# Two-layer trunk: attention, convolution and indexed attention with gated merge

A Trainium2 kernel in Tile, and a series of changes to it. Each change is traced through the code, then its result is given.

The kernel runs two layers over 256 tokens of width 2048, forming projections, branch outputs, gates and the output projection on TensorE. The fp32 operands of the projections are split into a high and a low float32r part: `high` copies a weight block on ScalarE, `low` subtracts on VectorE, and three partial products are summed in PSUM. `run` walks a list of weight units, loading and converting some units ahead, while `seven` replaces eight block products by seven with a stored sum `V` and stored differences `R5`, `U1` and `U2`. Activations return to feature order through `turned`, whose later steps are stepped from `background` when `count[0]` reaches the number stored in `pending`. Buffers rotate by tag (`raw`, `wh`, `wl`, `t4`, `ev`, `s8`), and accesses are ordered as the code is traced, so a tile must be written earlier in the code than it is read.

## The inputs

The reference program's inputs, by name, type and shape:

~~~text
x: float32 [1, 256, 2048]
norm_w: float32 [2, 2048]
w_in: float32 [2, 2048, 18064]
conv_w: float32 [2, 31, 1, 1024]
conv_b: float32 [2, 1024]
conv_ln_w: float32 [2, 1024]
conv_ln_b: float32 [2, 1024]
w_a_out: float32 [2, 1024, 2048]
w_b_out: float32 [2, 1024, 2048]
w_c_out: float32 [2, 1024, 2048]
w_out: float32 [2, 2048, 2048]
final_norm_w: float32 [2048]
~~~

## The kernel

This version passes the check below. Parts that the changes do not touch are left out, as marked.

~~~python
from contextlib import ExitStack, contextmanager, nullcontext
from functools import partial
import concourse.bass as bass
import concourse.tile as tile
from concourse import mybir
from concourse._compat import with_exitstack
F32 = mybir.dt.float32
F32R = mybir.dt.float32r
AF = mybir.ActivationFunctionType
ALU = mybir.AluOpType
AX = mybir.AxisListType
P = 128
S = 256
NT = S // P
D = 2048
KD = D // P
CW = 1024
KC = CW // P
DEPTH = 2
NH = 8
NIH = 16
TOPK = 64
TAPS = 31
PRE = 2
LATER = 10
URGENT = 10 ** 6
PAD = TAPS - 1
EPS = 1e-6
NEG = -1e30
TAKEN = -3e38
SCALE = float(128 ** -0.5)
WI_SCALE = float(16 ** -0.5 * 128 ** -0.5)
O_QA, O_KA, O_VA, O_ZA = 0, 1024, 1280, 1536
O_QI, O_KI, O_WI = 2560, 4608, 4736
O_UA, O_UG, O_ZB = 4752, 5776, 6800
O_QC, O_KC, O_VC, O_ZC, O_G = 7824, 8848, 9872, 10896, 11920
P_CW, P_CB, P_LW, P_LB, P_END = 0, 248, 256, 264, 272
C_NW, C_ID, C_ONE, C_CB, C_SM, C_UP, C_COS, C_SIN, C_PR = (
    0, 32, 160, 288, 544, 672, 800, 1056, 1312)
C_END = C_PR + DEPTH * P_END
@with_exitstack
def trunk(ctx: ExitStack, tc: tile.TileContext, x, w_in, xt, w_a, w_b, w_c, w_out,
          fnw, consts, out):
    nc = tc.nc
    cp = ctx.enter_context(tc.tile_pool(name="consts", bufs=1))
    wp = ctx.enter_context(tc.tile_pool(name="weights", bufs=1))
    sp = ctx.enter_context(tc.tile_pool(name="slots", bufs=1))
    tp = ctx.enter_context(tc.tile_pool(name="temps", bufs=1))
    dp = ctx.enter_context(tc.tile_pool(name="scratch", bufs=1, space=bass.MemoryType.DRAM))
    ap = ctx.enter_context(tc.tile_pool(name="acc", bufs=2, space=bass.MemoryType.PSUM))
    mp = ctx.enter_context(tc.tile_pool(name="mm", bufs=2, space=bass.MemoryType.PSUM))
    cst = cp.tile([P, C_END], F32, name="cst")
    xin = x.rearrange("(t p) d -> p t d", p=P)
    first = [None]
    def queued():
        return tc.issue_after(first[0].ins) if first[0] is not None else nullcontext()
    x0n = cp.tile([P, C_ID + S], F32, name="x0n")
    idle = tp.tile([P, P], F32, tag="dg", bufs=1, name="idle")
    nc.vector.memset(idle, 0.0)
    eps = cp.tile([P, 1], F32, name="eps")
    nc.vector.memset(eps, EPS)
    ident = cst[:, C_ID:C_ID + P]
    upper = cst[:, C_UP:C_UP + P]
    ones = cst[:, C_ONE:C_ONE + P]
    upper_r, ones_r = (cp.tile([P, P], F32R, name=n) for n in ("upper_r", "ones_r"))
    def heads(a, n):
        return a.unsqueeze(1).to_broadcast([a.shape[0], n, a.shape[-1]])
    smask2 = heads(cst[:, C_SM:C_SM + P], 2)
    cos1, sin1 = cst[:, C_COS:C_COS + S], cst[:, C_SIN:C_SIN + S]
    cos2, sin2 = heads(cos1, 2), heads(sin1, 2)
    uid = [0]
    def nm(s):
        uid[0] += 1
        return f"{s}_{uid[0]}"
    def slot(dt=F32):
        return sp.tile([P, KC, S], dt, tag="s8", bufs=13, name=nm("s8"))
    def long_slot():
        return sp.tile([P, KC, S + PAD], F32, tag="yT", bufs=1, name=nm("long"))[:, :, :S]
    def big():
        return [slot(), slot()]
    def at(b, k):
        return b[k // KC][:, k % KC, :]
    def parts(n):
        return [slot(F32R).rearrange("p (k w) t -> p k w t", w=2) for _ in range(n // 4)]
    class Lazy(list):
        def __init__(self, n, make):
            super().__init__([None] * n)
            self.make = make
        def __getitem__(self, i):
            if super().__getitem__(i) is None:
                self[i] = self.make()
            return super().__getitem__(i)
    def part(b, i, k, n=1, ts=slice(0, S)):
        return b[k // 4][:, k % 4:k % 4 + n, i, ts]
    def hi(b, k, n=1, ts=slice(0, S)):
        return part(b, 0, k, n, ts)
    def lo(b, k, n=1, ts=slice(0, S)):
        return part(b, 1, k, n, ts)
    def split_at(b, k, n, src, ts=slice(0, S)):
        split(hi(b, k, n, ts), lo(b, k, n, ts), src)
    def mm_tile():
        return mp.tile([P, 1024], F32, tag="mm", name=nm("mm"))
    def acc_tile():
        return ap.tile([P, 2, 512], F32, tag="acc", name=nm("acc"))
    def t4():
        return tp.tile([P, 1024], F32, tag="t4", bufs=4, name=nm("t4"))
    def ev():
        return tp.tile([P, 512], F32, tag="ev", bufs=3, name=nm("ev"))
    def small(w=16, bufs=8):
        return tp.tile([P, w], F32, tag=f"sm{w}", bufs=bufs, name=nm("sm"))
# ... lines 111 to 113 left out
    def advance(e):
        try:
            e[1] = count[0] + next(e[0])
        except StopIteration:
            stages.remove(e)
    pending = []
    @contextmanager
    def behind():
        with tc.high_priority(), tc.issue_after(newest_parts[0].ins), tc.issue_after(newest_parts[1].ins):
            yield
    def step_on(e):
        with behind():
            try:
                e[0] = count[0] + next(e[1])
            except StopIteration:
                pending.remove(e)
    tails = []
    def run_tails(now):
        while tails and tails[0][0] <= now:
            with behind():
                tails.pop(0)[1]()
    def settle():
        while pending:
            step_on(pending[0])
        run_tails(count[0] + 99)
    def background(mm):
        run_tails(count[0])
        while pending and pending[0][0] <= count[0]:
            step_on(pending[0])
        for e in stages[:2]:
            if e[1] <= count[0]:
                with tc.issue_after(mm.ins):
                    advance(e)
                break
    def start(gen):
        stages.append([gen, 0])
    def finish():
        while stages:
            advance(stages[0])
    hold = [False]
    def drain(after):
        if hold[0]:
            return
        while waiting and waiting[0][0] <= 0:
            with tc.issue_after(after.ins):
                for f in waiting.pop(0)[1]:
                    f()
            break
        for it in waiting:
            it[0] -= 1
    def flush():
        with tc.issue_after(newest_parts[1].ins):
            while waiting:
                for f in waiting.pop(0)[1]:
                    f()
    newest = [None]
    newest_parts = [None, None]
    def load_unit(w, k0, kn, segs, dst=None):
        n = sum(c for _, c in segs)
        raw = wp.tile([P, kn, n], F32, tag="raw", bufs=4, name=nm("raw"))
        if dst is None:
            dst = (wp.tile([P, kn, n], F32R, tag=t, bufs=3, name=nm(t)) for t in ("wh", "wl"))
        count[0] += 1
        with tc.high_priority():
            o = 0
            for c0, c in segs:
                src = w[k0 * P:(k0 + kn) * P, c0:c0 + c].rearrange("(k p) c -> p k c", p=P)
                if count[0] == 1:
                    for k in range(kn):
                        nc.scalar.dma_start(raw[:, k, o:o + c], src[:, k, :])
                else:
                    with queued():
                        dma = nc.sync.dma_start(raw[:, :, o:o + c], src)
                    if count[0] <= 8:
                        first[0] = dma
                o += c
            if count[0] == 8:
                with queued():
                    first[0] = nc.sync.dma_start(cst, consts)
        return (raw, *dst)
    def high(u):
        with tc.high_priority():
            newest_parts[0] = nc.scalar.copy(u[1], u[0])
    def low(u):
        with tc.high_priority():
            newest_parts[1] = sub = nc.vector.tensor_sub(u[2], u[0], u[1].bitcast(F32))
        drain(sub)
    def unit(*args, **kw):
        u = load_unit(*args, **kw)
        high(u)
        low(u)
        return u[1:]
    def mult(o, lhsT, rhs, start, stop):
        newest[0] = nc.tensor.matmul(o, lhsT, rhs, start=start, stop=stop, skip_group_check=True)
        return newest[0]
    def chunk_T(w, c0, n, act, nk):
# ... lines 210 to 212 left out
        for k0 in range(0, nk, ku):
            wh, wl = unit(w, k0, ku, [(c0, n)])
            for k in range(ku):
                both = act[(k0 + k) // 4][:, (k0 + k) % 4]
                for f in range(nf):
                    mult(acc[:, f, :].rearrange("p (w t) -> p w t", w=2), wh[:, k, f * P:(f + 1) * P],
                         both, k0 + k == 0, False)
            for k in range(ku):
                for f in range(nf):
                    mm = mult(acc[:, f, :S], wl[:, k, f * P:(f + 1) * P], hi(act, k0 + k)[:, 0, :],
                              False, k0 + k == nk - 1)
            background(mm)
        return acc[:, :nf, :]
    def away(srcs, tmp, offset=None):
        n = len(srcs)
        k = srcs[0].shape[1]
        tmp = tmp.rearrange("p (t b k i) -> p t b k i", b=4, k=k, i=32)
        z = dp.tile([n, 4, 32, 4, k * 32], F32, tag=f"z{k}", bufs=4, name=nm("z"))
# ... lines 231 to 238 left out
    def back(z, y):
        nc.gpsimd.dma_start(y.rearrange("p (t a) k i -> p t (a k i)", a=4), z.rearrange("t b c a e -> (b c) t (a e)"))
    def turned(srcs, use, later=LATER, tmp=None, offset=None, least=None):
        n = len(srcs)
        if tmp is None:
            tmp = tp.tile([P, n * 512], F32, tag="zt", bufs=1, name=nm("zt"))
        c = srcs[0].shape[1]
        z = away([v.rearrange("p (k e) -> p k e", e=P) for v in srcs], tmp[:, :n * c], offset)
        def rest():
            y = tp.tile([P, n * 512], F32, tag="zy", bufs=1, name=nm("zy"))
            y = y[:, :n * c].rearrange("p (u k i) -> p u k i", u=n * 4, i=32)
            back(z, y)
            yield later - 2 if least is None else max(least, c0 + later - count[0])
            yield from use(y)
        c0 = count[0]
        pending.append([c0 + 2, rest()])
    def by_feature(y):
        return y.rearrange("p u k i -> p k u i")
    def blocks(v):
        return v.rearrange("p k (u i) -> p k u i", i=32)
    def chunk_F(w, c0, act, nk, use, later=LATER):
        turned(chunk_N(w, [(c0, 512)], act, nk), use, later)
    def total(acc, dst):
        with tc.high_priority():
            nt = acc.shape[2] // 2
            nc.scalar.copy(dst, acc[:, :, nt:])
            nc.vector.tensor_add(dst, acc[:, :, :nt], dst)
    def summed(acc):
        nf = acc.shape[1]
        v = ev()[:, :nf * acc.shape[2] // 2]
        v3 = v.rearrange("p (f t) -> p f t", f=nf)
        total(acc, v3)
        return v, v3
    def chunk_first(act, units, accs=None, ks=(0, KD)):
        acc = accs or token_accs()
        for k0 in range(*ks, 2):
            ks, between, *at = units(k0)
            order = [(n, u) for n in range(3) for u in ks]
            if between:
                order = [(n, u) for u in ks for n in range(2)] + [(2, u) for u in ks]
            for m, (n, (k, w_)) in enumerate(order):
                if between and m == (at or [len(ks)])[0]:
                    between()
                j, i = ((0, 0), (0, 1), (1, 0))[n]
# ... lines 283 to 288 left out
    def opens(acc):
        if any(acc is v for v in opened):
            return False
        opened.append(acc)
        return True
    def token_products(accs, n, w_, act, k0, ku, nk, ts, banks=False):
        for i, j in ((0, 0), (1, 0), (0, 1)):
            for t, acc in zip(ts, accs):
                for k in range(ku):
                    a = part(act, i, k0 + k, 1, slice(t * P, (t + 1) * P))[:, 0, :]
                    mm = mult(acc[:, :n], a, w_[j][:, k, :], opens(acc) if banks else k0 + k == 0 and i == 0 and j == 0,
                              k0 + k == nk - 1 and j == 1)
        return mm
    def token_accs():
        acc = acc_tile()
        return [acc[:, t, :] for t in range(NT)]
    def chunk_N(w, segs, act, nk, ku=2, accs=None, ks=None, banks=False):
        n = sum(c for _, c in segs)
        if accs is None:
            accs = token_accs()
        for k0 in range(*(ks or (0, nk)), ku):
            background(token_products(accs, n, unit(w, k0, ku, segs), act, k0, ku, nk, range(NT), banks))
        return accs
    class Unit:
        size, before, now, after = 1, (), (), ()
        def __init__(self, load, products, more=None):
            self.load, self.products, self.more = load, products, more
    def plain(w, c0, act, k0, accs, nk, banks=False, ts=range(NT)):
        def products(u):
            return token_products(accs(), 512, u[1:], act, k0, 2, nk, ts, banks)
        def load():
            u = load_unit(w, k0, 2, [(c0, 512)])
            count[0] -= 1
            return u
        return Unit(load, products)
    def halves(tiles):
        return [v[:, i * 512:(i + 1) * 512] for v in tiles for i in range(2)]
    def quarters(v):
        v = v.rearrange("p (k a) t -> p k (a t)", a=2)
        return [v[:, i, :] for i in range(4)]
    def forms(v):
        (a11, a12), (a21, a22) = ([v[:, i * 4:i * 4 + 4, t * P:(t + 1) * P] for i in range(2)] for t in range(NT))
        nc.vector.tensor_sub(a22, a21, a22)
        nc.vector.tensor_sub(a21, a21, a11)
        nc.vector.tensor_sub(a11, a11, a22)
        nc.vector.tensor_sub(a12, a12, a11)
    def seven(w, c0, act, sums, banks, keep):
        X, Y, Z, W = banks
        grow = {}
        V, U2, U1, R5 = keep
        def block(b, h):
            k, n = (int(i) - 1 for i in b)
            k = k * 4 + h * 2
            return w[k * P:(k + 2) * P, c0 + n * 512:c0 + (n + 1) * 512].rearrange("(k p) c -> p k c", p=P)
        def fetch(g, b):
            grow[g] = slot().rearrange("p (k a) t -> p k (a t)", a=2)
            with tc.high_priority():
                for h in range(2):
                    nc.sync.dma_start(grow[g][:, h * 2:h * 2 + 2, :], block(b, h))
        def sub(h, g, add, a, k0, t, bank):
            ts, hs = slice(t * P, (t + 1) * P), slice(h * 2, h * 2 + 2)
            def load():
                if g not in grow:
                    u = load_unit(w, 4 + h * 2, 2, [(c0, 512)])
                    count[0] -= 1
                    return u
                return (grow[g][:, hs, :],
                        *(wp.tile([P, 2, 512], F32R, tag=v, bufs=3, name=nm(v)) for v in ("wh", "wl")))
            def more():
                with tc.high_priority():
                    nc.gpsimd.dma_start(grow[g][:, hs, :], block(add, h), accum_op=ALU.add)
            def products(u):
                for i, j in ((0, 0), (1, 0), (0, 1)):
                    for k in range(2):
                        mm = mult(bank, part(a, i, k0 + h * 2 + k, 1, ts)[:, 0, :], u[1 + j][:, k, :],
                                  opens(bank), False)
                return mm
            u = Unit(load, products, more if add else None)
            u.size = 0.5
            return u
        subs = [sub(h, *v) for v in (("all", "12", act, 0, 0, X), ("21", None, act, 4, 0, X),
                                     ("all", "22", sums, 4, 1, Z), ("two", "12", sums, 4, 0, Z),
                                     ("all", "21", sums, 0, 0, Y), ("two", None, sums, 0, 1, Y),
                                     ("all", None, act, 4, 1, W)) for h in range(2)]
        subs[1].now = [lambda: nc.scalar.copy(V, X)]
        subs[5].now = [lambda: nc.vector.tensor_sub(R5, Z, V)]
        subs[9].now = [lambda: nc.vector.tensor_sub(U1, Y, V)]
        subs[11].now = [lambda: nc.vector.tensor_sub(U2, V, Y)]
        return fetch, subs, {(0, 1): U2, (1, 0): U1, (1, 1): R5}
    def run(units, tasks):
        tasks = list(tasks)
        got = {}
        def ahead(n):
            if n + 4 < len(units):
                for f in units[n + 4].before:
                    f()
                got[n + 4] = units[n + 4].load()
            if 0 <= n + 2 < len(units):
                high(got[n + 2])
                low(got[n + 2])
                if units[n + 2].more:
                    units[n + 2].more()
        for n in range(-4, 0):
            ahead(n)
        for n, u in enumerate(units):
            ahead(n)
            count[0] += u.size
            run_tails(count[0])
            mm = u.products(got.pop(n))
            with tc.high_priority():
                for f in u.now:
                    f()
                for f in u.after:
                    tasks.insert(0, f)
                if u.size == 1 and tasks:
                    tasks.pop(0)()
            background(mm)
        with tc.high_priority():
            for f in tasks:
                f()
# ... lines 409 to 421 left out
    def warm_sqrt():
        d = small(1)
        tc.keep_in_program_order(nc.scalar.activation(d, eps, AF.Sqrt))
    def diag_cols(r):
        h, l = pair(S)
        with tc.high_priority(offset=URGENT):
            for t in range(NT):
# ... lines 429 to 432 left out
    def split(h, l, src):
        nc.scalar.copy(h, src)
        nc.vector.tensor_sub(l, src, h.bitcast(F32))
    def pair(n):
        return tuple(tp.tile([P, n], F32R, tag=t, bufs=1, name=nm(t)) for t in ("ph", "pl"))
    def rope_F(dst, y):
        k = y.shape[2]
        s = t4()[:, :k * S].rearrange("p (u k i) -> p u k i", k=k, i=32)
        nc.scalar.copy(s[0:64], y[64:128])
        nc.scalar.copy(s[64:128], y[0:64])
        yield 1
        c, d = (v.rearrange("p (u i) -> p u i", i=32).unsqueeze(2).to_broadcast([P, S // 32, k, 32])
                for v in (cos1, sin1))
        nc.vector.tensor_mul(y, y, c)
        nc.vector.tensor_mul(s, s, d)
        nc.vector.tensor_add(blocks(dst), by_feature(y), by_feature(s))
# ... lines 449 to 468 left out
    def sigmoid_of(y):
        sg = t4().rearrange("p (u k i) -> p u k i", k=4, i=32)
        nc.scalar.activation(sg, y, AF.Sigmoid)
        return sg
    def gate(c0, o, b, w, hx, done=None):
# ... lines 474 to 481 left out
        for k in range(0, KC, 4):
            chunk_F(w, c0 + k * P, hx, KD, partial(use, k), LATER + 2 if k else LATER - 1)
    def tap(yT, cv, pr, c, q):
        wq = pr[:, P_CW + c * TAPS + q:P_CW + c * TAPS + q + 1]
        o = cv[:, c, :]
        if q == 0:
            nc.vector.tensor_scalar(o, yT[:, c, 0:S], wq, pr[:, P_CB + c:P_CB + c + 1], op0=ALU.mult, op1=ALU.add)
        else:
            nc.vector.scalar_tensor_tensor(o, yT[:, c, q:q + S], wq, o, op0=ALU.mult, op1=ALU.add)
    def x_squares(xc, ssq, q, ts, offset=URGENT):
        n = xc[0].shape[-1]
        sq = ev()
        with tc.high_priority(offset=offset):
            for xt, t in zip(xc, ts):
                nc.scalar.activation(sq[:, :n], xt, AF.Square, accum_out=ssq[:, t, q:q + 1])
    def x_parts_F(xn, k, nw, y):
        xT, ux = xn
        xs = xT[k // KC][:, k % KC:k % KC + 4, :]
        nc.vector.tensor_mul(blocks(xs), by_feature(y), nw[:, k:k + 4].unsqueeze(2).unsqueeze(3).to_broadcast([P, 4, S // 32, 32]))
        late_split(ux, k, xs)
        yield 0
    def late_split(b, k, src):
        h = hi(b, k, 4)
        nc.scalar.copy(h, src)
        tails.append([count[0] + 1, partial(nc.vector.tensor_sub, lo(b, k, 4), src, h.bitcast(F32))])
    def ssq_total(ssq):
        s = small(2)[:, :ssq.shape[1]]
        with tc.high_priority(offset=URGENT):
            nc.vector.reduce_sum(s, ssq, axis=AX.X)
        return s
    x1 = dp.tile([NT, P, D], F32, name="x1")
    def next_x():
        return Lazy(KD // KC, slot), Lazy(KD // 4, lambda: parts(4)[0])
    xn = next_x()
    def load_x(k, n=2):
        with tc.high_priority(offset=URGENT), queued():
            first[0] = nc.sync.dma_start(xn[0][k // KC][:, k % KC:k % KC + n, :], xt[:, C_ID + k * S:C_ID + (k + n) * S].rearrange("p (k t) -> p k t", t=S))
# ... lines 519 to 522 left out
    for layer in range(DEPTH):
# ... lines 524 to 530 left out
        rb = tp.tile([P, S], F32, tag="rb", bufs=1, name=nm("rb"))
        seg = [[(O_UG, 512)], [(O_UA, 512)]]
        with tc.manual_schedule(engines={nc.vector.engine}), ExitStack() as order:
# ... lines 534 to 543 left out
            def low_x(i):
                k = i * 2
                xs = xT[k // KC][:, k % KC:k % KC + 2, :]
                nc.vector.tensor_sub(lo(hx, k, 2), xs, hi(hx, k, 2).bitcast(F32))
            def spread(dg):
                rps = mm_tile()
                with tc.high_priority(offset=URGENT), tc.issue_after(newest[0].ins):
                    for i, v in enumerate(dg):
                        nc.tensor.matmul(rps[:, :S], ones_r, v, start=i == 0, stop=i == 1)
                nc.scalar.copy(rb, rps[:, :S])
# ... lines 554 to 572 left out
            loaded, ready = [], []
            def load(n=1):
                for _ in range(n):
                    if todo:
                        loaded.append(load_unit(w, *todo.pop(0)))
# ... lines 578 to 584 left out
            def advance_units(k0):
                load()
                convert()
                return next_unit(k0), None
            def next_unit(k0):
                _, wh, wl = ready.pop(0)
                return [(k0 + k, (wh[:, k, :], wl[:, k, :])) for k in range(wh.shape[1])]
            state = {}
            def x_at(k):
                return xT[k // KC][:, k % KC, :] if layer or k else x0n[:, C_ID:]
            def x_high(k):
                for j in range(k, k + 2):
                    nc.scalar.activation(hi(ux, j)[:, 0, :], x_at(j), AF.Copy, scale=nw[:, j:j + 1])
            def x_low(k):
                for j in range(k, k + 2):
                    nc.vector.scalar_tensor_tensor(lo(ux, j)[:, 0, :], x_at(j), nw[:, j:j + 1],
                                                   hi(ux, j)[:, 0, :].bitcast(F32), op0=ALU.mult, op1=ALU.subtract)
# ... lines 602 to 619 left out
            def by_both(u):
                nc.scalar.copy(u[1][:, 0, :], u[0][:, 0, :])
                nc.vector.tensor_copy(u[1][:, 1, :], u[0][:, 1, :])
                low(u)
                ready.append(loaded.pop(0))
# ... lines 625 to 632 left out
            def total_square():
                ps = mm_tile()
                for t in range(NT):
                    nc.tensor.matmul(ps[:, t:t + 1], state["sum"][:, t * P:(t + 1) * P], ones[:, :1], start=True, stop=True)
                state["r"] = rsqrt_mean(ps[:, :NT], D)
                state["dg"] = diag_cols(state["r"])
# ... lines 639 to 658 left out
                    def between():
                        by_both(loaded[0])
                        load_x(6)
                        load()
# ... lines 663 to 676 left out
            def early(k0):
                step(2)
                load_x(8)
                load()
                return next_unit(k0), None
            def start_1(k0):
                if k0 == 6:
                    state["r"] = rsqrt_mean(ssq_total(ssq), D)
                    state["dg"] = diag_cols(state["r"])
                return advance_units(k0)
# ... lines 687 to 702 left out
            def last_x():
                with tc.high_priority():
                    for i in (2, 1):
                        low_x(KD // 2 - i - 1)
                        scale_x(KD // 2 - i)
                    low_x(KD // 2 - 1)
# ... lines 709 to 712 left out
        yT = sp.tile([P, KC, S + PAD], F32, tag="yT", bufs=1, name=nm("yT"))
        nc.vector.memset(yT[:, :, 0:PAD], 0.0)
        cv = slot()
        def taps(j, yT=yT, cv=cv, pr=pr):
            ops = []
            for c in range(j * 4, j * 4 + 4, 2):
                for q in range(TAPS):
                    for d in range(2):
                        ops.append(partial(tap, yT, cv, pr, c + d, q))
            while ops:
                n = 1 + (len(waiting) % 3 > 0)
                waiting.append([4, ops[:n]])
                ops = ops[n:]
        def use_u(j, y, yT=yT):
            nc.scalar.copy(blocks(yT[:, j * 4:j * 4 + 4, PAD:]), by_feature(y))
            taps(j)
            yield 0
        with tc.high_priority():
            for t in range(NT):
                nc.vector.scalar_tensor_tensor(sgs[t], ua[t], state["r"][:, t:t + 1], sgs[t], op0=ALU.mult, op1=ALU.mult)
        turned(sgs, partial(use_u, 0))
        g = chunk_N(w, [(O_UG + 4 * P, 512)], hx, KD)
        sgs = [ev() for _ in range(NT)]
# ... lines 736 to 739 left out
        with tc.high_priority():
            for t in range(NT):
                nc.vector.tensor_mul(sgs[t], a[t], sgs[t])
        turned(sgs, partial(use_u, 1))
        qi = [slot(F32R).rearrange("p a b -> p (a b)").rearrange("p (h t) -> p h t", t=P) for _ in range(2)]
        qi0 = slot().rearrange("p a b -> p (a b)")
# ... lines 746 to 749 left out
        def use_i(h, e, y, qi=qi, qi0=qi0, indexed=indexed):
            nt = S - TOPK
            nc.vector.tensor_add(y[:, 4:6], y[:, 4:6], y[:, 6:8])
            for c0, u in ((TOPK, slice(0, 4)), (0, slice(4, 6))):
                ec = blocks(e[:, :, c0:c0 + (u.stop - u.start) * 32])
                nc.vector.tensor_add(ec, ec, by_feature(y[:, u]))
            s = t4()[:, :4 * nt].rearrange("p (k t) -> p k t", k=4)
            nc.scalar.copy(s[0:64], e[64:128])
            nc.scalar.copy(s[64:128], e[0:64])
            yield 1
            for v, c in ((e, cos1), (s, sin1)):
                nc.vector.tensor_mul(v, v, heads(c[:, TOPK:], 4))
            nc.vector.tensor_add(qi0[:, h * TOPK:(h + 4) * TOPK].rearrange("p (k t) -> p k t", k=4), e[:, :, :TOPK],
                                 s[:, :, :TOPK])
            nc.vector.tensor_add(e[:, :, TOPK:], e[:, :, TOPK:], s[:, :, TOPK:])
            split(*(v[:, h:h + 4, :] for v in qi), e[:, :, TOPK:])
            indexed.append(h)
        hq = slot(F32R).rearrange("p a (b t) -> p (a b) t", t=P)
        for v in range(KD // 4):
            nc.scalar.copy(hq[:, v * 4:v * 4 + 4, :].rearrange("p k (w t) -> p k w t", w=2), hx[v][:, :, :, TOPK:P])
        kiT = sp.tile([P, 1, S], F32, tag="kiT", bufs=1, name=nm("kiT"))
        va = [sp.tile([P, NT, 2 * P], F32R, tag=v, bufs=1, name=nm(v)) for v in ("vah", "val")]
        wi = small(NIH, 2)
        wi2 = tp.tile([P, NIH // 2], F32, tag="wi2", bufs=1, name=nm("wi2"))
        def use_ki(y, ki=ki, kiT=kiT):
            yield from rope_F(kiT, y)
            split(*ki, kiT)
        def key_index_values():
            a = chunk_N(w, [(O_KI, P + NIH), (O_VA, 256)], hx, KD)
            turned([v[:, :P] for v in a], use_ki, LATER - 3)
            for t in range(NT):
                with tc.high_priority():
                    split(va[0][:, t, :], va[1][:, t, :], a[t][:, P + NIH:P + NIH + 256])
# ... lines 783 to 789 left out
        for h in range(0, NIH, 4):
# ... lines 791 to 794 left out
            for k0 in range(0, KD, 2):
                wh, wl = unit(w, k0, 2, [(O_QI + h * P, 512)])
                for k in range(2):
                    kk = k0 + k
                    for i in range(2):
                        mult(acc[:, 0, :], part(hx, i, kk, 1, slice(P, S))[:, 0, :], wh[:, k, :], kk + i == 0,
                             kk == KD - 1 and i == 1)
                    mult(acc[:, 1, :], hq[:, kk, :], wh[:, k, :], kk == 0, kk == KD - 1)
                for k in range(2):
                    kk = k0 + k
                    for f in range(4):
                        mm = mult(low_[:, f, :], wl[:, k, f * P:(f + 1) * P], hi(hx, kk)[:, 0, TOPK:],
                                  kk == 0 and f % 2 == 0, kk == KD - 1)
                background(mm)
            e = t4()[:, :4 * (S - TOPK)].rearrange("p (k t) -> p k t", k=4)
            with tc.high_priority():
                nc.scalar.copy(e, low_)
            turned([acc[:, 0, :], acc[:, 1, :]], partial(use_i, h, e), LATER + 1 if h < NIH - 4 else LATER - 2)
        kaT = sp.tile([P, 2, S], F32, tag="kaT", bufs=1, name=nm("kaT"))
        rope(chunk_T(w, O_KA, 256, hx, KD), kaT)
        qk = slot(F32R)
        split(qk[:, 0:2, :], qk[:, 2:4, :], kaT)
        bias = {}
        def choose(sc, bs, cb, rows):
            for _ in range(TOPK // 8):
                m8 = small(8)[rows, :]
                nc.vector.max(m8, sc)
                nc.vector.match_replace(sc, m8, sc, TAKEN)
            nc.vector.tensor_scalar(bs, sc, -2e38, NEG, op0=ALU.is_gt, op1=ALU.mult)
            nc.vector.tensor_tensor(bs, bs, cb, op=ALU.min)
        def index_first(qi0=qi0, kiT=kiT, wi2=wi2, bias=bias, indexed=indexed):
            while len(indexed) < NIH // 4:
                yield 1
            cb = cst[:, C_CB + P:C_CB + S]
            sc = tp.tile([P, S], F32, tag="sc", bufs=2, name=nm("sc"))[:, :P]
            bs = tp.tile([P, S], F32, tag="bias", bufs=2, name=nm("bias"))
# ... lines 831 to 850 left out
        def index(qi=qi, ki=ki, wi=wi, bias=bias, indexed=indexed):
# ... lines 852 to 854 left out
            sc = tp.tile([P, S], F32, tag="sc", bufs=2, name=nm("sc"))
            bs = tp.tile([P, S], F32, tag="bias", bufs=2, name=nm("bias"))
# ... lines 857 to 876 left out
        def use_a(h, y, qaT=qaT, roped=roped):
            yield from rope_F(qaT[:, h:h + 4, :], y)
            roped[h] = count[0]
# ... lines 880 to 883 left out
        def use_q(h, y, qcT=qcT):
            nc.scalar.mul(blocks(qcT[:, h:h + 4, :]), by_feature(y), SCALE)
            yield 0
# ... lines 887 to 952 left out
        def use_k(h, y, kcT=kcT):
            nc.scalar.copy(blocks(kcT[:, h:h + 4, :]), by_feature(y))
            yield 0
# ... lines 956 to 968 left out
        def diag(b):
            return (b[:, :512].rearrange("p (h t) -> p h t", h=2)[:, :, 0:P],
                    b[:, 512:768].rearrange("p (h t) -> p h t", h=2))
        stuck = []
        def stick(h0, stuck=stuck, qcT=qcT, kcT=kcT, vcr=vcr, diag=diag):
            kp = [sp.tile([P, NT, 2 * P], F32R, tag=v, bufs=1, name=nm(v)).rearrange("p a (b t) -> p (a b) t", t=P)
# ... lines 975 to 1024 left out
            vp = [sp.tile([P, NT, 2 * P], F32R, tag=v, bufs=1, name=nm(v)).rearrange("p a b -> p (a b)")
# ... lines 1026 to 1045 left out
        def sticks(stick=stick):
            for h0 in range(0, NH, 4):
                yield from stick(h0)
        start(sticks())
        def mean_parts(v):
            h, l = pair(S)
            nc.scalar.activation(h, v, AF.Copy, scale=1.0 / CW)
            nc.vector.scalar_tensor_tensor(l, v, 1.0 / CW, h.bitcast(F32), op0=ALU.mult, op1=ALU.subtract)
            return h, l
        def summed_parts(ps, vs):
            for i, v in enumerate(vs):
                nc.tensor.matmul(ps, ones_r, v, start=i == 0, stop=i == 1)
# ... lines 1058 to 1108 left out
        for b in (0, 2):
            gx = ga if b == 0 else gc
            for j in range(4):
# ... lines 1112 to 1117 left out
                if b == 2 and j == 3:
                    finish()
                    gb = parts(KC)
                    gate(O_ZB, cv, gb, w, hx)
                    hs, v = parts(KC), long_slot()
                    for i in (0, 4):
                        nc.vector.tensor_add(v[:, i:i + 4, :], hi(hx, i, 4).bitcast(F32), lo(hx, i, 4).bitcast(F32))
                    forms(v)
                    for i in (4, 0):
                        split_at(hs, i, 4, v[:, i:i + 4, :])
                g = chunk_N(w, [(O_G + b * D + j * 512, 512)], hx, KD)
                sg = [ev() for _ in range(NT)]
# ... lines 1130 to 1138 left out
        X, W, Z, Y = halves([mm_tile(), mm_tile()])
        og = O_G + D
        keep = halves([t4(), t4()])
        fetch, subs, extra = seven(w, og + 1024, hx, hs, (X, Y, Z, W), keep)
        units = []
        tasks = []
        for j in range(4):
# ... lines 1146 to 1159 left out
            def turn(j):
                turned([mg[j // 2][:, j % 2, t, :] for t in range(NT)], partial(use_m, j), LATER - 1 - (j == 3))
            def close(j, t, y, sg):
                merge(1, j, t, y[0], sg)
                if t == NT - 1:
                    turn(j)
            gs = [plain(w, og + j * 512, hx, k, partial(g.__getitem__, 0), KD, j > 1) for k in range(8 * (j > 1), KD, 2)]
            ys = [plain(w_b[layer], j * 512, gb, k, partial(y.__getitem__, 0), KC) for k in range(0, KC, 2)]
            gs[-1].now = [partial(gates, j, g, sg)]
            close = [partial(close, j, t, y, sg) for t in range(NT)]
            if j < 3:
                ys[-1].after = close[::-1]
            else:
                tasks = close
            units.append((gs, ys))
        (g0, y0), (g1, y1), (g2, y2), (g3, y3) = units
        units = g0 + y0 + g1 + y1 + g2 + y2 + g3 + y3
        for n, *b in ((0, "all", "11"), (8, "two", "22")):
            units[n].before = [partial(fetch, *b)]
        for n, u in enumerate(subs):
            units.insert(2 + n + 24 * n // 13, u)
        with tc.manual_schedule(engines={nc.vector.engine}):
            run(units, [])
        last = layer == DEPTH - 1
        warm_sqrt()
        if last:
            ssq = small(8).rearrange("p (t j) -> p t j", t=NT)
            xf = [slot(), slot()]
            xfr = [v.rearrange("p a b -> p (a b)") for v in xf]
# ... lines 1189 to 1191 left out
        else:
            ssq = small(8).rearrange("p (t j) -> p t j", t=NT)
            xn = next_x()
        nwn = cst[:, C_NW + (DEPTH - 1) * KD:C_NW + DEPTH * KD]
        def residual(c0, n):
            xc = t4()[:, :NT * n].rearrange("p (t d) -> p t d", t=NT)
            with tc.high_priority():
                if layer == 0:
                    nc.sync.dma_start(xc, xin[:, :, c0:c0 + n])
                else:
                    nc.sync.dma_start(xc, x1[:, :, c0:c0 + n].rearrange("t p d -> p t d"))
            return xc
        def emit_x(xc, accs, q, c0, ts):
            n = xc.shape[-1]
            with tc.high_priority(offset=URGENT):
                for a_, t in zip(accs, ts):
                    nc.vector.tensor_add(xc[:, t, :], a_, xc[:, t, :])
            sq = ev()
            for t in ts:
                with tc.high_priority(offset=URGENT):
                    nc.scalar.activation(sq[:, :n], xc[:, t, :], AF.Square, accum_out=ssq[:, t, q:q + 1])
                nc.vector.tensor_mul(xfr[t][:, c0:c0 + n], xc[:, t, :], fwr[:, c0:c0 + n])
        wo = w_out[layer]
        p0 = 0 if last else 2
        X, W, Z, Y = [v[:, i * 512:(i + 1) * 512] for v in (mm_tile(), mm_tile()) for i in range(2)]
        acc = {p0: [X, W], p0 + 1: [Z, Y]}
        xcs = {}
        def accs(q):
            if q not in acc:
                acc[q] = [acc_tile().rearrange("p t c -> p (t c)")[:, :512] for _ in range(NT)] if q == 3 else token_accs()
            return acc[q]
        def ask(q):
            xcs[q] = residual(q * 512, 512)
        def arrive(q):
            xc = xcs[q]
            for t in range(NT):
                nc.vector.tensor_add(xc[:, t, :], acc[q][t], xc[:, t, :])
                if (q - p0, t) in extra:
                    nc.vector.tensor_add(xc[:, t, :], xc[:, t, :], extra[q - p0, t])
        def leave(q):
            xc, c0 = xcs[q], q * 512
            x_squares([xc[:, t, :] for t in range(NT)], ssq, q, range(NT))
            if last:
                for t in range(NT):
                    nc.vector.tensor_mul(xfr[t][:, c0:c0 + 512], xc[:, t, :], fwr[:, c0:c0 + 512])
            else:
                turned([xc[:, t, :] for t in range(NT)], partial(x_parts_F, xn, c0 // P, nwn), LATER - 2 - (q == 3),
                       t4() if q == 1 else None, least=3)
                nc.scalar.dma_start(x1[:, :, c0:c0 + 512].rearrange("t p d -> p t d"), xc)
        sums = parts(KC)
        fetch, subs, extra = seven(wo, p0 * 512, mx, sums, (X, Y, Z, W), quarters(slot()))
        tasks += [partial(split_at, sums, i, 4, mf[0][:, i:i + 4, :]) for i in (4, 0)]
        def stretch(q, *ks):
            return [plain(wo, q * 512, mx, k, partial(accs, q), KD, q in (p0, p0 + 1)) for k in ks]
        def closing(q, *ks):
            us = stretch(q, *ks)
            us[0].before = [partial(ask, q)]
            us[-1].after = [partial(leave, q), partial(arrive, q)]
            return us
        if last:
            units = (stretch(2, *range(0, 12, 2)) + stretch(0, 8, 10) + closing(2, 12, 14) + stretch(3, 0, 2, 4, 6)
                     + closing(0, 12, 14) + closing(1, 8, 10, 12, 14))
        else:
            units = (stretch(0, *range(0, 12, 2)) + stretch(1, *range(0, 12, 2)) + closing(0, 12, 14)
                     + closing(1, 12, 14) + closing(2, 8, 10, 12, 14) + closing(3, 8, 10, 12, 14))
        for n, *b in ((0, "all", "11"), (5, "two", "22")):
            units[n].before = [*units[n].before, partial(fetch, *b)]
        for n, u in enumerate(subs):
            units.insert(2 + 2 * n, u)
        with tc.manual_schedule(engines={nc.vector.engine}):
            run(units, tasks)
        if not last:
            continue
# ... lines 1265 to 1269 left out
        c0, n = 1536, 512
        xc = residual(c0, n)
        accs = acc[3]
        oh, ol = ([slot(F32R).rearrange("p (k a) t -> p k (a t)", a=2) for _ in range(2)] for _ in range(2))
# ... lines 1274 to 1276 left out
        for t in range(NT):
            m, r, b = (small(1) for _ in range(3))
            kn, hf, ss = known[:, t:t + 1], half[:, t:t + 1], ssq[:, t, 3:4]
            if t < NT - 1:
                for h in range(2):
                    token_products([accs[t]], n, (oh[h], ol[h]), mx, KC + h * 4, 4, KD, [t])
                emit_x(xc, [accs[t]], 3, c0, [t])
            else:
                token_products([accs[t]], n, (oh[0], ol[0]), mx, KC, 4, KD, [t])
                token_products([accs[t]], n, (oh[1], ol[1]), mx, KC + 4, 2, KD - 2, [t])
                with tc.high_priority(offset=URGENT):
                    nc.vector.tensor_add(xc[:, t, :], accs[t], xc[:, t, :])
                sa, kn, hf = (small(1) for _ in range(3))
                sq = ev()
                for j, (pt, s_) in enumerate(((mm_tile(), sa), (mm_tile(), ss))):
# ... lines 1292 to 1296 left out
                    with tc.high_priority(offset=URGENT):
                        nc.vector.tensor_add(xc[:, t, js], pt[:, :256], xc[:, t, js])
                        nc.scalar.activation(sq[:, js], xc[:, t, js], AF.Square, accum_out=s_)
                        if j == 0:
# ... lines 1301 to 1335 left out
def kernel(x, norm_w, w_in, conv_w, conv_b, conv_ln_w, conv_ln_b, w_a_out, w_b_out, w_c_out, w_out,
# ... lines 1337 to 1340 left out
    def col(a, k):
        return np.asarray(a).reshape(DEPTH, k, P).transpose(2, 0, 1)
# ... lines 1343 to 1353 left out
    for name, a in ins.items():
        a = np.ascontiguousarray(a)
        arrays[f"in_{name}_dram"] = a
        args.append(nc.dram_tensor(f"in_{name}_dram", a.shape, mybir.dt.from_np(a.dtype), kind="ExternalInput").ap())
    args.append(nc.dram_tensor("out_0_dram", (S, D), F32, kind="ExternalOutput").ap())
# ... lines 1359 to 1363 left out
~~~

## The check

Each version is built for the chip and then run in the instruction-level simulator with its race detector on. The run must end, and the outputs must be finite and agree with the reference within bounds. A version can fail by a data race (a PSUM bank conflict among them), a semaphore race, a deadlock, NaN or inf, wrong values, a read of memory that it has not written, or a refusal by the build. The simulator fills memory that was never written with NaN and refuses most reads of bytes that still belong to an earlier tile. Tile gives a tile its slot at its first write; tiles of one tag take their slots in the order in which the code first writes them, while other ready work may be reordered; a deadlock over slots is found when the kernel is built.

## Change 1, to the kernel above

~~~diff
--- before.py
+++ after.py
@@ -54,8 +54,8 @@
     first = [None]
     def queued():
         return tc.issue_after(first[0].ins) if first[0] is not None else nullcontext()
-    x0n = cp.tile([P, C_ID + S], F32, name="x0n")
-    idle = tp.tile([P, P], F32, tag="dg", bufs=1, name="idle")
+    x0n = sp.tile([P, C_ID + S], F32, tag="yT", bufs=1, name="x0n")
+    idle = tp.tile([P, P], F32, tag="sc", bufs=2, name="idle")
     nc.vector.memset(idle, 0.0)
     eps = cp.tile([P, 1], F32, name="eps")
     nc.vector.memset(eps, EPS)
@@ -170,7 +170,7 @@
     newest_parts = [None, None]
     def load_unit(w, k0, kn, segs, dst=None):
         n = sum(c for _, c in segs)
-        raw = wp.tile([P, kn, n], F32, tag="raw", bufs=4, name=nm("raw"))
+        raw = wp.tile([P, kn, n], F32, tag="raw", bufs=5, name=nm("raw"))
         if dst is None:
             dst = (wp.tile([P, kn, n], F32R, tag=t, bufs=3, name=nm(t)) for t in ("wh", "wl"))
         count[0] += 1
@@ -309,6 +309,12 @@
         for k0 in range(*(ks or (0, nk)), ku):
             background(token_products(accs, n, unit(w, k0, ku, segs), act, k0, ku, nk, range(NT), banks))
         return accs
+    homes = [0]
+    def weight_parts():
+        homes[0] += 1
+        if homes[0] % 4 == 0:
+            return [v.rearrange("p (k c) -> p k c", k=2) for v in pair(1024)]
+        return [wp.tile([P, 2, 512], F32R, tag=t, bufs=3, name=nm(t)) for t in ("wh", "wl")]
     class Unit:
         size, before, now, after = 1, (), (), ()
         def __init__(self, load, products, more=None):
@@ -317,7 +323,7 @@
         def products(u):
             return token_products(accs(), 512, u[1:], act, k0, 2, nk, ts, banks)
         def load():
-            u = load_unit(w, k0, 2, [(c0, 512)])
+            u = load_unit(w, k0, 2, [(c0, 512)], weight_parts())
             count[0] -= 1
             return u
         return Unit(load, products)
@@ -349,11 +355,10 @@
             ts, hs = slice(t * P, (t + 1) * P), slice(h * 2, h * 2 + 2)
             def load():
                 if g not in grow:
-                    u = load_unit(w, 4 + h * 2, 2, [(c0, 512)])
+                    u = load_unit(w, 4 + h * 2, 2, [(c0, 512)], weight_parts())
                     count[0] -= 1
                     return u
-                return (grow[g][:, hs, :],
-                        *(wp.tile([P, 2, 512], F32R, tag=v, bufs=3, name=nm(v)) for v in ("wh", "wl")))
+                return (grow[g][:, hs, :], *weight_parts())
             def more():
                 with tc.high_priority():
                     nc.gpsimd.dma_start(grow[g][:, hs, :], block(add, h), accum_op=ALU.add)
@@ -370,10 +375,10 @@
                                      ("all", "22", sums, 4, 1, Z), ("two", "12", sums, 4, 0, Z),
                                      ("all", "21", sums, 0, 0, Y), ("two", None, sums, 0, 1, Y),
                                      ("all", None, act, 4, 1, W)) for h in range(2)]
-        subs[1].now = [lambda: nc.scalar.copy(V, X)]
-        subs[5].now = [lambda: nc.vector.tensor_sub(R5, Z, V)]
-        subs[9].now = [lambda: nc.vector.tensor_sub(U1, Y, V)]
-        subs[11].now = [lambda: nc.vector.tensor_sub(U2, V, Y)]
+        subs[1].after = [lambda: nc.scalar.copy(V, X)]
+        subs[5].after = [lambda: nc.vector.tensor_sub(R5, Z, V)]
+        subs[9].after = [lambda: nc.vector.tensor_sub(U1, Y, V)]
+        subs[11].after = [lambda: nc.vector.tensor_sub(U2, V, Y)]
         return fetch, subs, {(0, 1): U2, (1, 0): U1, (1, 1): R5}
     def run(units, tasks):
         tasks = list(tasks)
@@ -767,7 +772,7 @@
         hq = slot(F32R).rearrange("p a (b t) -> p (a b) t", t=P)
         for v in range(KD // 4):
             nc.scalar.copy(hq[:, v * 4:v * 4 + 4, :].rearrange("p k (w t) -> p k w t", w=2), hx[v][:, :, :, TOPK:P])
-        kiT = sp.tile([P, 1, S], F32, tag="kiT", bufs=1, name=nm("kiT"))
+        kiT = tp.tile([P, S], F32, tag="rb", bufs=1, name=nm("kiT")).unsqueeze(1)
         va = [sp.tile([P, NT, 2 * P], F32R, tag=v, bufs=1, name=nm(v)) for v in ("vah", "val")]
         wi = small(NIH, 2)
         wi2 = tp.tile([P, NIH // 2], F32, tag="wi2", bufs=1, name=nm("wi2"))
@@ -1235,8 +1240,8 @@
                 for t in range(NT):
                     nc.vector.tensor_mul(xfr[t][:, c0:c0 + 512], xc[:, t, :], fwr[:, c0:c0 + 512])
             else:
-                turned([xc[:, t, :] for t in range(NT)], partial(x_parts_F, xn, c0 // P, nwn), LATER - 2 - (q == 3),
-                       t4() if q == 1 else None, least=3)
+                turned([xc[:, t, :] for t in range(NT)], partial(x_parts_F, xn, c0 // P, nwn), LATER - (5, 4, 2, 3)[q],
+                       t4() if q == 1 else None, least=3 + (q == 2))
                 nc.scalar.dma_start(x1[:, :, c0:c0 + 512].rearrange("t p d -> p t d"), xc)
         sums = parts(KC)
         fetch, subs, extra = seven(wo, p0 * 512, mx, sums, (X, Y, Z, W), quarters(slot()))
~~~

Every fourth unit takes `pair(1024)`, `raw` gets five buffers, `x0n`, `idle` and `kiT` move to shared tags, two delays in `leave` shrink, and the bank snapshots of `seven` move from `now` to `after`. Two things are to be checked: whether `V`, `R5`, `U1` and `U2` are taken before later products enter their banks, and whether `kiT` and `rb` never need their slot together.

In `seven`, subs 4 to 7 all accumulate into Z, and `R5` must be `Z - V` with only subs 4 and 5 in it. `run` puts an `after` at the head of `tasks` and pops one task only at a unit of size 1; subs have size 0.5.

In the middle branch `units.insert(2 + n + 24 * n // 13, u)` puts sub 5 at index 16 and sub 6 at 19. Index 17 is the last y0 unit, and its own `after` places both `close` calls ahead of `R5`. Index 17 pops the first, index 18 the second, index 19 multiplies sub 6 into Z, and index 20 pops `R5`. `opens(bank)` is false for sub 6, and the Trainium skill's PSUM page states that such a matmul adds to written elements. `R5` therefore holds a foreign half product. It is the correction `(1, 1)`: tokens 128 to 255 of the last gate block come out wrong. In this list `V`, `U1` and `U2` are popped at the next whole unit, in time.

`spread` writes `rb` in a layer's opening and `use_ki` writes `kiT` later in that layer, so the two alternate.

Verdict: it gives wrong values.

Result: the version gave wrong values.

~~~text
output 0 (1, 256, 2048): relative error 2.872e-01 (under 2e-2 is asked for); farthest at (0, 188, 375): -3.5100762844085693 for 2.5639593601226807
~~~

## Change 2, to the kernel above

~~~diff
--- before.py
+++ after.py
@@ -309,6 +309,12 @@
         for k0 in range(*(ks or (0, nk)), ku):
             background(token_products(accs, n, unit(w, k0, ku, segs), act, k0, ku, nk, range(NT), banks))
         return accs
+    homes = [0]
+    def weight_parts():
+        homes[0] += 1
+        if homes[0] % 4 == 0:
+            return [v.rearrange("p (k c) -> p k c", k=2) for v in pair(1024)]
+        return [wp.tile([P, 2, 512], F32R, tag=t, bufs=3, name=nm(t)) for t in ("wh", "wl")]
     class Unit:
         size, before, now, after = 1, (), (), ()
         def __init__(self, load, products, more=None):
@@ -317,7 +323,7 @@
         def products(u):
             return token_products(accs(), 512, u[1:], act, k0, 2, nk, ts, banks)
         def load():
-            u = load_unit(w, k0, 2, [(c0, 512)])
+            u = load_unit(w, k0, 2, [(c0, 512)], weight_parts())
             count[0] -= 1
             return u
         return Unit(load, products)
@@ -349,11 +355,10 @@
             ts, hs = slice(t * P, (t + 1) * P), slice(h * 2, h * 2 + 2)
             def load():
                 if g not in grow:
-                    u = load_unit(w, 4 + h * 2, 2, [(c0, 512)])
+                    u = load_unit(w, 4 + h * 2, 2, [(c0, 512)], weight_parts())
                     count[0] -= 1
                     return u
-                return (grow[g][:, hs, :],
-                        *(wp.tile([P, 2, 512], F32R, tag=v, bufs=3, name=nm(v)) for v in ("wh", "wl")))
+                return (grow[g][:, hs, :], *weight_parts())
             def more():
                 with tc.high_priority():
                     nc.gpsimd.dma_start(grow[g][:, hs, :], block(add, h), accum_op=ALU.add)
@@ -379,16 +384,16 @@
         tasks = list(tasks)
         got = {}
         def ahead(n):
-            if n + 4 < len(units):
-                for f in units[n + 4].before:
+            if n + 7 < len(units):
+                for f in units[n + 7].before:
                     f()
-                got[n + 4] = units[n + 4].load()
-            if 0 <= n + 2 < len(units):
-                high(got[n + 2])
-                low(got[n + 2])
-                if units[n + 2].more:
-                    units[n + 2].more()
-        for n in range(-4, 0):
+                got[n + 7] = units[n + 7].load()
+            if 0 <= n + 3 < len(units):
+                high(got[n + 3])
+                low(got[n + 3])
+                if units[n + 3].more:
+                    units[n + 3].more()
+        for n in range(-7, 0):
             ahead(n)
         for n, u in enumerate(units):
             ahead(n)
~~~

Every fourth unit now takes its split weights from `pair(1024)`, and `run` loads seven units ahead and converts three ahead. Two things are to be checked: whether four `raw` slots serve loads issued before the conversion that frees the oldest, and whether `wh`, `wl`, `ph` and `pl` together hold the parts of every unit converted but not yet multiplied.

`raw` has `bufs=4`, and `ahead(n)` calls `units[n + 7].load()` before `high(got[n + 3])`. Where every unit takes `raw`, load n + 7 is the fourth after load n + 3 and needs its slot. A slot is taken at the first write, so this DMA waits for `high` and `low` of unit n + 3. Those read a block loaded earlier and need nothing of unit n + 7, so no circle closes. Where a sub with `g` in `grow` lies between, the slot's former unit is older and was converted in an earlier `ahead`.

`weight_parts` is called once per load, in `plain` and in both branches of `sub`, so one unit in four uses `ph`, `pl` and three use `wh`, `wl`. `ahead(n)` converts unit n + 3 before the products of n, so four units are live: three in `bufs=3`, one in `bufs=1`. In either pair of tags unit n + 3 takes over the slot of unit n - 1. The matmuls of n - 1 were traced one turn earlier with parts already converted, so every part stays until it is read.

Verdict: it passes the check.

Result: the version passed the check.

## Change 3, on top of change 2

~~~diff
--- before.py
+++ after.py
@@ -384,16 +384,16 @@
         tasks = list(tasks)
         got = {}
         def ahead(n):
-            if n + 7 < len(units):
-                for f in units[n + 7].before:
+            if n + 5 < len(units):
+                for f in units[n + 5].before:
                     f()
-                got[n + 7] = units[n + 7].load()
+                got[n + 5] = units[n + 5].load()
             if 0 <= n + 3 < len(units):
                 high(got[n + 3])
                 low(got[n + 3])
                 if units[n + 3].more:
                     units[n + 3].more()
-        for n in range(-7, 0):
+        for n in range(-5, 0):
             ahead(n)
         for n, u in enumerate(units):
             ahead(n)
~~~

The load distance in `run` drops from seven units to five, with conversion still three units ahead and `weight_parts` unchanged. Two things are to be checked: whether the `t4` tiles taken by `ask` and `leave` can all get slots in the order now written, and whether `wh`, `wl`, `ph` and `pl` keep each unit's parts until its products have read them.

In layer 0 the w_out list holds 24 whole units, with sub n inserted at index 2 + 2n. The first unit of each `closing` stands at index 23, 27, 30 and 34, so with a distance of five `ask` runs at 18, 22, 25 and 29. `leave(1)` takes its `t4()` at index 30. That makes five tiles for `bufs=4`, the temporary last, so it needs the slot of the first `xc`. `arrive(0)` runs at index 25 and `leave(0)` at 27; both precede index 30 and neither touches the temporary, so the slot comes free. In the last layer the run asks for three `xc` tiles and `leave` takes the branch without `t4()`.

Slots of the weight parts are taken in `high` and `low`, still at unit n + 3, not in the load. Units n to n + 3 are then converted and unmultiplied. `homes[0] % 4` gives one of them `ph`, `pl` and three `wh`, `wl` with `bufs=3`. The write for n + 3 replaces the parts of n - 1, whose products stand one turn earlier in the code, so no parts are lost.

Verdict: it passes the check.

Result: the version passed the check.
